# A change to a kernel

A Trainium2 kernel in Tile. Each change is traced through the code before it is run; then its result is given, and at the end why.

## The inputs

From the reference program:

~~~python
D_MODEL = 1024
BATCH = 1
SEQ = 512
DEPTH = 1
GRID_W = 64
CTX_LEN = 256
MIX_WIDTH = D_MODEL
FOURIER_HEAD_DIM = 64
FOURIER_WIDTH = MIX_WIDTH // 4
FOURIER_HEADS = FOURIER_WIDTH // FOURIER_HEAD_DIM
SSD_WIDTH = MIX_WIDTH - FOURIER_WIDTH
SSD_HEAD_DIM = 64
SSD_HEADS = SSD_WIDTH // SSD_HEAD_DIM
SSD_GROUPS = 4
SSD_STATE = 128
GROUP_STATE = SSD_GROUPS * SSD_STATE
CONV_WIDTH = 3
CHUNK = 128
D_FF = 2816
N_MOD = 9
MACARON_WEIGHT = 0.5
EPS = 1e-6
CONV_DIM = GROUP_STATE + SSD_WIDTH + GROUP_STATE
PROJ_WIDTH = FOURIER_WIDTH + SSD_WIDTH + CONV_DIM + 2 * SSD_HEADS
DEPTH_2 = 2
HEAD_DIM = 64
BLOCK = 128
ROPE_THETA = 10000.0
FOX_HEADS = 8
DSA_HEADS = 8
IDX_HEADS = 4
IDX_DIM = 64
DSA_TOPK_MAX = 256
RET_HEADS = 8
SWA_Q_HEADS = 8
SWA_KV_HEADS = 2
SWA_WINDOW = 128
N_BRANCH = 4
BRANCH_WIDTH = 8 * HEAD_DIM
N_IN = sum(COL_SIZES)
_drawn_inputs = setup_inputs
def setup_inputs(seed=0):
    out = dict(first_inputs(seed))
    for name, value in second_inputs(seed + 1).items():
        if name != "x":
            out[name + "_2"] = value
    return out
def setup_inputs(seed=0):
    import zlib
    import numpy as np
    out = dict(_drawn_inputs(seed))
    spreads = {}
    factors = {'conv_b': 2.938,
     'd_skip': 3.075,
     'forget_bias_2': 40.416,
     'ret_norm_2': 6.945,
     'attn_sinks_2': 97.107,
     'ffn_norm_2': 3.054,
     'conv_b_2': 5.849,
     'final_norm_2': 21.71}
    for name, (base, spread) in spreads.items():
        noise = np.random.default_rng([zlib.crc32(name.encode()), seed]).standard_normal(out[name].shape)
        drawn = base * np.exp(spread * noise) if base else spread * noise
        out[name] = jnp.asarray(drawn.astype(out[name].dtype))
    for name, factor in factors.items():
        out[name] = (out[name] * factor).astype(out[name].dtype)
    return out
~~~

## The kernel

This version passes the check below. Parts that the changes do not touch are left out, as marked.

~~~python
from contextlib import ExitStack
import numpy as np
import concourse.bass as bass
import concourse.tile as tile
from concourse import mybir
F32 = mybir.dt.float32
F32R = mybir.dt.float32r
BF16 = mybir.dt.bfloat16
I32 = mybir.dt.int32
AF = mybir.ActivationFunctionType
ALU = mybir.AluOpType
AX = mybir.AxisListType
PSUM = bass.MemoryType.PSUM
D = 1024
T = 512
TC = 256
KT = D // 128
FF = 2816
NF = FF // 128
EPS = 1e-6
SLOT = 1024
# ... lines 22 to 31 stand in the diff
        self.ptags = {a: b.split() for a, b in (x.split(":") for x in spec.split("/"))}
    def ps(self, kind):
        tags = self.ptags[kind]
# ... lines 35 to 49 stand in the diff
            s = slice(a, a + step)
            nc.scalar.copy(hi[:, s], raw[:, s])
            nc.vector.tensor_tensor(lo[:, s], raw[:, s], hi.bitcast(F32)[:, s], op=ALU.subtract)
        return hi, lo
    def mm_fm(self, out, parts, cols):
        nc = self.nc
        ops = []
        for (hi, lo), ldw, c0, m, h in parts:
            for k, (hh, hl) in enumerate(h):
                a = hi[:, k * ldw + c0:k * ldw + c0 + m]
                ops += [(a, hh), (a, hl)]
        for (hi, lo), ldw, c0, m, h in parts:
            ops += [(lo[:, k * ldw + c0:k * ldw + c0 + m], hh) for k, (hh, hl) in enumerate(h)]
        for i, (a, b) in enumerate(ops):
            nc.tensor.matmul(out, a, b[:, cols], start=(i == 0), stop=(i == len(ops) - 1))
    def split(self, hi, lo, src):
        self.nc.scalar.copy(hi, src)
        self.nc.vector.tensor_tensor(lo, src, hi.bitcast(F32), op=ALU.subtract)
    def rsqrt(self, pool, v, shape, q):
        nc = self.nc
        t = pool.tile(shape, I32, name="rq" + q, tag="rq" + q, bufs=2)
        y = pool.tile(shape, F32, name="ry" + q, tag="ry" + q, bufs=2)
        w = pool.tile(shape, F32, name="rw" + q, tag="rw" + q, bufs=2)
        nc.vector.tensor_scalar(t, v.bitcast(I32), 1, None, op0=ALU.logical_shift_right)
        nc.vector.tensor_scalar(y.bitcast(I32), t, -1, 0x5F3759DF, op0=ALU.mult, op1=ALU.add)
        for _ in range(3):
            nc.vector.tensor_tensor(w, y, y, op=ALU.mult)
# ... lines 77 to 92 stand in the diff
        for j in range(n // 128):
# ... lines 94 to 104 stand in the diff
            if shift is None:
                nc.scalar.copy(hh[:, cols], t)
                nc.vector.tensor_tensor(hl[:, cols], t, hh.bitcast(F32)[:, cols], op=ALU.subtract)
            else:
                b = shift[:, k:k + 1]
# ... lines 110 to 123 stand in the diff
        self.wp = es.enter_context(tc.tile_pool(name="wp", bufs=1))
        self.tmp = es.enter_context(tc.tile_pool(name="tmp", bufs=2))
        self.psum = es.enter_context(tc.tile_pool(name="psum", bufs=2, space=PSUM))
        self.pturn = {}
        self.banks("x:px s pt/m:y")
        c = self.const
# ... lines 130 to 140 stand in the diff
                for k in range(KT)]
    def v(self, name):
        a, n = VEC[name]
        return self.vec[:, a:a + n]
    def ada_setup(self):
        nc, c = self.nc, self.const
        cc = c.tile([128, KT, 2], F32, name="cc")
        nc.sync.dma_start(cc, self.I["cc"])
        sc = c.tile([128, KT, 2], F32, name="sc")
        nc.scalar.activation(sc, cc, AF.Silu)
        self.c4 = c.tile([128, KT, 4], F32R, name="c4")
        nc.scalar.copy(self.c4[:, :, 0:2], sc)
        nc.vector.tensor_tensor(self.c4[:, :, 2:4], sc, self.c4.bitcast(F32)[:, :, 0:2], op=ALU.subtract)
        self.comb = c.tile([4, 2], F32, name="comb")
        nc.scalar.dma_start(self.comb, self.I["comb"])
        self.mod = c.tile([128, 9, KT, 2], F32, name="mod")
    def ada_chunk(self, j):
        nc = self.nc
        m, q = divmod(j, 4)
        t = self.ps("a")
        ps = t[0:4, 0:256]
        for a in range(2):
            w = self.wchunk(self.I["ada_w"][j, a])
            for i in range(2):
# ... lines 165 to 179 stand in the diff
        return t
    def mod_gate(self, m, g, name, w, f):
        t = self.const.tile([128, KT], F32, name=name)
        self.nc.vector.scalar_tensor_tensor(t, self.mod[:, m, :, w], f, g, op0=ALU.mult, op1=ALU.mult)
        return t
    def ffn(self, nm, h, y, n, q, groups, pool, side=(), halves=False):
        nc = self.nc
        side = list(side)
        each = -(-len(side) // (NF - 6))
# ... lines 189 to 195 stand in the diff
            else:
                pg = self.proj(self.wchunk(gu[f, 0]), h, n)
                pu = self.proj(self.wchunk(gu[f, 1]), h, n)
            sl = self.tmp.tile([128, 512], F32, name="sl", tag="sl", bufs=2)[:, :n]
            nc.scalar.activation(sl, pg, AF.Silu)
            nc.vector.tensor_tensor(sl, sl, pu, op=ALU.mult)
            for _ in range(each):
                if side:
                    side.pop(0)()
            return sl
        def take(ct, cols, t, fi):
            if fi == 0:
                nc.scalar.copy(y[ct][:, cols], t)
            else:
                nc.vector.tensor_tensor(y[ct][:, cols], y[ct][:, cols], t, op=ALU.add)
# ... lines 211 to 236 left out
        for cols, then in groups:
# ... lines 238 to 246 left out
        nc.scalar.activation(o, ps, AF.Identity, bias=bias, scale=taps[2] if lag == 2 else taps[1])
# ... lines 248 to 254 left out
    def conv_mix(self, ps, n, t, out):
        taps = [self.v(f"cw{j}")[:, t:t + 1] for j in range(3)]
        acc = self.tmp.tile([128, 512], F32, name="sl", tag="sl", bufs=2)
        self.conv3(ps, n, taps, self.v("cb")[:, t:t + 1], acc, 1)
        self.nc.scalar.activation(out, acc[:, :n], AF.Silu)
    def to_tm(self, src, n, dst, pool=None):
# ... lines 261 to 266 left out
    def softplus(self, dtr, nt, pool, q):
# ... lines 268 to 272 left out
        nc.vector.tensor_tensor(x, dtr, self.dtb.unsqueeze(1).to_broadcast(sh), op=ALU.add)
        u = new("spu")
        nc.vector.scalar_tensor_tensor(u, x, -1.0, x, op0=ALU.mult, op1=ALU.max)
        nc.scalar.activation(u, u, AF.Exp, scale=-1.0)
# ... lines 277 to 279 left out
        nc.vector.tensor_tensor(dt, u, x, op=ALU.add)
        da = new("spa")
        nc.vector.tensor_tensor(da, dt, self.na.unsqueeze(1).to_broadcast(sh), op=ALU.mult)
        return dt, da
    def mix_setup(self):
        nc, c = self.nc, self.const
# ... lines 286 to 296 stand in the diff
                self.mm_fm(t[:, cols], [(w, m, 0, m, h)], cols)
        return out
    def proj(self, w, h, n, m=128):
        t = self.ps("x")[:m, :n]
        self.mm_fm(t, [(w, m, 0, m, h)], slice(0, n))
        return t
    def dt_proj(self, h, n, pool, q):
        nc = self.nc
        p = self.proj(self.wchunk(self.I["w_dt"], KT * 24), h, n, 24)
        d = pool.tile([24, n], F32, name="dtf" + q)
        nc.scalar.copy(d, p)
        r = pool.tile([128, n // 128, 24], F32, name="dtr" + q)
        self.to_tm(d, n, r)
        return self.softplus(r, n // 128, pool, q)
    def ctx_states(self, h, pool, hout):
        nc = self.nc
        dt, da = self.dt_proj(h, TC, pool, "c")
# ... lines 314 to 350 left out
    def fourier(self, h, pool, mixt):
        nc, I = self.nc, self.I
# ... lines 353 to 361 left out
        ws = []
# ... lines 363 to 373 left out
        for p in range(2):
# ... lines 375 to 377 left out
            for c in range(4):
                t = self.ps("m")
                nc.tensor.matmul(t[:, :256], u[:, c * 128:(c + 1) * 128], ws[p], start=True, stop=True)
                nc.vector.tensor_copy(us[:, c, p, :], t[:, :256])
        for p in range(2):
            t = self.ps("m")
            for i in range(8):
                a, c = divmod(i, 4)
# ... lines 386 to 392 stand in the diff
        xs = pool.tile([128, 4, 384], F32, name="xsT", tag="xsT", bufs=2)
        bm = pool.tile([128, 4, 256], F32, name="bmT", tag="bmT", bufs=1)
        for u in range(2):
            p = self.proj(self.wchunk(self.I["w_bm"][2 * pr + u]), h, T)
            f = pool.tile([128, T], F32, name="bmF", tag="bmF", bufs=2)
            self.conv_mix(p, T, 10 + 2 * pr + u, f)
            self.to_tm(f, T, bm[:, :, u * 128:(u + 1) * 128])
            bmF.append(f)
        for u in range(3):
            p = self.proj(self.wchunk(self.I["w_xs"][3 * pr + u]), h, T)
            f = pool.tile([128, T], F32, name="xsF", tag="xsF", bufs=2)
            self.conv_mix(p, T, 4 + 3 * pr + u, f)
            self.to_tm(f, T, xs[:, :, u * 128:(u + 1) * 128])
        for u in range(2):
            p = self.proj(self.wchunk(self.I["w_cm"][2 * pr + u]), h, T)
# ... lines 408 to 413 stand in the diff
        def heads(a):
            return a.rearrange("p (h e) -> p h e", e=64)
        hp = [[None] * 4, [None] * 4]
        for d in range(2):
            order = range(4) if d == 0 else range(3, -1, -1)
            cur = h0[d][pr]
            for i, c in enumerate(order):
                hp[d][c] = cur
# ... lines 422 to 433 left out
        for c in range(4):
# ... lines 435 to 439 left out
            for m in (self.le, self.ge):
# ... lines 441 to 443 left out
                cb.append(a)
            xd = []
            for d in range(2):
                a = pool.tile([128, 6, 64], F32, name="xd", tag="xd", bufs=4)
                nc.gpsimd.tensor_tensor(a, heads(xs[:, c, :]), col(dt[:, c, :], d), op=ALU.mult)
                xd.append(a)
            ms = []
            for g in range(2):
# ... lines 452 to 461 stand in the diff
                mm = []
                for d in range(2):
                    a = pool.tile([128, 3, 128], F32, name="mm", tag="mm", bufs=4)
                    nc.vector.tensor_tensor(a, e, cb[d][:, g, :].unsqueeze(1).to_broadcast([128, 3, 128]), op=ALU.mult)
                    mm.append(a)
                ms.append(mm)
# ... lines 468 to 473 left out
            yc = heads(yt)
# ... lines 475 to 477 left out
            for d in range(2):
                yo = self.ps("m")
                for g in range(2):
                    nc.tensor.matmul(yo[:, g * 192:(g + 1) * 192], cmF[g][:, ch], hp[d][c][:, 3 * g:3 * g + 3, :],
# ... lines 482 to 484 left out
                nc.gpsimd.tensor_tensor(yc, yc, a, op=ALU.add)
            nc.vector.tensor_tensor(y[:, c, :], y[:, c, :], yt, op=ALU.mult)
            for g in range(2):
# ... lines 488 to 543 stand in the diff
        s = slice(c * 128, (c + 1) * 128)
        for k in range(k0, k0 + nk):
            b = hi[:, (k - k0) * cw:(k - k0 + 1) * cw]
            nc.tensor.matmul(out, h[k][0][:, s], b, start=(k == 0), stop=False)
            nc.tensor.matmul(out, h[k][1][:, s], b, start=False, stop=False)
# ... lines 549 to 563 stand in the diff
        nc.vector.tensor_scalar(z, u, 2.0, None, op0=ALU.add)
        nc.vector.reciprocal(z, z)
# ... lines 566 to 568 left out
        for j in (15, 13, 11, 9, 7, 5, 3):
            nc.vector.scalar_tensor_tensor(u, u, 2.0 / j, z2, op0=ALU.add, op1=ALU.mult)
        nc.vector.scalar_tensor_tensor(u, u, 2.0, z, op0=ALU.add, op1=ALU.mult)
    def layer_setup(self, pool):
        nc, I = self.nc, self.I
# ... lines 574 to 602 left out
    def proj_tm(self, l, name, j, h, take):
        ws = [self.wchunk(self.I[f"L_{name}"][l, j, a]) for a in range(2)]
# ... lines 605 to 609 left out
    def softmax_pv(self, s, n, negm, sums, hcol, y, ycol, vs, flip):
        nc, p = self.nc, self.at
        e = p.tile([128, T], F32, name="ae", tag="ae", bufs=2)[:, :n]
        nc.scalar.activation(e, s, AF.Exp, bias=negm, scale=-1.0, accum_out=sums[:, hcol:hcol + 1])
        pt = self.ps("t")
# ... lines 615 to 624 left out
    def y_out(self, yps, rec, nh, qt, j0):
# ... lines 626 to 637 left out
        src = t[:, :nj * 128].rearrange("p (j q) -> p j q", j=nj)
        hh, hl = self.yt
        cols = slice(qt * 128, (qt + 1) * 128)
        nc.scalar.copy(hh[:, j0:j0 + nj, cols], src)
        nc.vector.tensor_tensor(hl[:, j0:j0 + nj, cols], src, hh.bitcast(F32)[:, j0:j0 + nj, cols], op=ALU.subtract)
    def dsa_index(self, l, h):
        nc, p = self.nc, self.at
        srcs = [(self.I["L_kB"][l, 0], SLOT, 128), (self.I["L_vB"][l], KT * 76, 76)]
# ... lines 646 to 655 left out
        for ps in pq:
# ... lines 657 to 722 left out
        nc.scalar.activation(u, u, AF.Exp, scale=-1.0)
# ... lines 724 to 729 left out
        ps = self.ps("m")
# ... lines 731 to 789 left out
        def take(i, ps):
            t = p.tile([128, T], F32, name="aq", tag="aq", bufs=4)
            self.rope(ps, t)
            q.append(t)
        self.proj2(l, "qD", h, take)
        return q, k, v, sk, nsk
    def swa(self, q, k, v, sk, nsk):
        nc = self.nc
        for qt in range(4):
# ... lines 799 to 802 left out
            for i in range(4):
                for b in range(2):
                    hd = i + 4 * b
# ... lines 806 to 818 left out
    def ret_proj(self, l, h):
        nc, p = self.nc, self.at
        q, k = [], []
        for nm, tag, dst in (("qC", "aq", q), ("kC", "ak", k)):
            def take(i, ps, tag=tag, dst=dst):
                t = p.tile([128, T], F32, name=tag, tag=tag, bufs=4)
                self.rope(ps, t)
                dst.append(t)
# ... lines 827 to 838 left out
    def ret(self, l, q, k, v, g):
        nc, p = self.nc, self.at
        rb = [p.tile([128, 4, 128], F32, name="rx", tag="rx", bufs=2) for _ in range(2)]
        for t in rb:
            nc.gpsimd.memset(t, 0.0)
        rn = p.tile([128, 512], F32, name="rr", tag="rr", bufs=2)
        nc.scalar.dma_start(rn, self.I["retn"][l])
        cur = None
        for c in range(4):
            ch = slice(c * 128, (c + 1) * 128)
            y = self.ps("y")
            for b in range(2):
# ... lines 851 to 856 left out
                for u in range(4):
                    hd = 2 * u + b
# ... lines 859 to 872 left out
            if c < 3:
# ... lines 874 to 879 left out
                up = self.ps("s")
# ... lines 881 to 884 left out
                for a in range(2):
                    r = slice(64 * a, 64 * a + 64)
                    src = up.rearrange("p (i e) -> p i e", i=4)[r, :, 64 * a:64 * a + 64]
# ... lines 888 to 899 left out
            sq = p.tile(sh, F32, name="aet", tag="aet", bufs=2)
# ... lines 901 to 912 left out
        for ct in cts:
# ... lines 914 to 917 left out
    def branch(self, l, n, first, cts):
        nc = self.nc
        hh, hl = self.yt
        yt = [(hh[:, j, :], hl[:, j, :]) for j in range(4)]
        for ct in cts:
            if ct % 2 == 0:
                self.wb = self.wchunk(self.I["L_br"][l, n, ct // 2])
            pb = self.ps("x")
            self.mm_fm(pb, [(self.wb, 256, (ct % 2) * 128, 128, yt)], slice(0, T))
            e, m = self.sg[n, ct], self.merged[ct]
            if first:
                nc.vector.scalar_tensor_tensor(m, e, 1.0, pb, op0=ALU.add, op1=ALU.mult)
            else:
                nc.vector.scalar_tensor_tensor(e, e, 1.0, pb, op0=ALU.add, op1=ALU.mult)
                nc.vector.tensor_tensor(m, m, e, op=ALU.add)
    def merged_branch(self, l, n, first, h, attend):
        self.gates(l, n, h, range(4))
        with self.tc.high_priority(offset=AHEAD):
            attend()
        for a in (0, 2, 4, 6):
            self.branch(l, n, first, range(a, a + 2))
            if a < 4:
                self.gates(l, n, h, range(a + 4, a + 6))
    def attention(self, l, h):
# ... lines 942 to 946 left out
        def take(i, ps):
            t = self.at.tile([128, T], F32, name="aq", tag="aq", bufs=4)
            self.rope(ps, t)
            qB.append(t)
        self.proj2(l, "qB", h, take)
# ... lines 952 to 956 left out
        self.banks("x:px s pt/m:y")
    def ffn2(self, l, h, x, groups, pool):
# ... lines 959 to 965 stand in the diff
                ps = first.pop(0) if first else self.proj(self.wchunk(up[f, u]), h, T)
                ft = f + u * NF
                o = pool.tile([128, T], F32, name=f"cv{u}", tag=f"cv{u}", bufs=2)
                self.conv3(ps, T, [vb[f"w{j}"][:, ft:ft + 1] for j in range(3)], vb["b"][:, ft:ft + 1], o, 2)
                cv.append(o)
            nc.scalar.activation(cv[0], cv[0], AF.Silu)
            nc.vector.tensor_tensor(cv[0], cv[0], cv[1], op=ALU.mult)
            return cv[0]
        def take(ct, cols, t, fi):
            nc.vector.tensor_tensor(x[ct][:, cols], x[ct][:, cols], t, op=ALU.add)
        self.ffn_down(self.I["L_dn"][l], tile_, T, "x", groups, pool, take)
    def tiles(self, pool, n, q):
        return [pool.tile([128, n], F32, name=f"{q}{k}") for k in range(KT)]
    def run(self):
        tc, nc, I = self.tc, self.nc, self.I
        H = (slice(0, 256), slice(256, 512))
# ... lines 982 to 1056 stand in the diff
            gm = self.mod_gate(5, self.v("mxpost"), "gm", 0, 1.0)
            g2 = self.mod_gate(8, self.v("f2post"), "g2", 0, 0.5)
            s2 = self.mod_scale(7, self.v("f2pre"), "s2", 0)
            def after_mix(c):
                def f():
# ... lines 1062 to 1069 stand in the diff
                def after_ffn(c):
                    def f():
                        self.post_norm_add(x, y, c, g2)
                        self.norm_split(x, c, h, self.v("an0"))
                        for k in range(KT):
                            nc.sync.dma_start(lx[0][k][:, c], x[k][:, c])
                    return f
                self.ffn("f2", h, y, T, "x", [(c, after_ffn(c)) for c in H], fp, halves=True)
            rb.close()
            self.layer_setup(es.enter_context(tc.tile_pool(name="lc", bufs=1)))
            for l in range(2):
# ... lines 1081 to 1084 left out
                with tc.tile_pool(name="at", bufs=1) as self.at:
# ... lines 1086 to 1090 left out
                with tc.tile_pool(name="mh", bufs=1) as mh:
# ... lines 1092 to 1100 left out
                def after_layer(c):
                    def f():
                        if l == 0:
                            self.norm_split(x, c, h, self.v("an1"))
                            for k in range(KT):
                                nc.sync.dma_start(lx[1][k][:, c], x[k][:, c])
                        else:
                            self.final(x, c)
                    return f
# ... lines 1110 to 1115 stand in the diff
        g = self.v("final")
        for k in range(KT):
# ... lines 1118 to 1121 left out
    cols, at = [], 0
# ... lines 1123 to 1127 left out
    return np.ascontiguousarray(np.concatenate(cols, axis=1))
# ... lines 1129 to 1144 left out
def mix_consts():
    t = np.arange(128)
    a, b = t[:, None], t[None, :]
    tri = np.stack([a > b, a < b, a <= b, a >= b, a == b], axis=1).astype(np.float32)
# ... lines 1149 to 1159 left out
    return dict(tri=tri, dft_d=dd, dft_c=np.ascontiguousarray(c), dft_s=np.ascontiguousarray(s))
# ... lines 1161 to 1163 left out
def layer_consts():
# ... lines 1165 to 1175 left out
    le = (n[:, None] <= n[None, :]).astype(np.float32)
# ... lines 1177 to 1241 left out
    ins = {k: nc.dram_tensor(k, a.shape, mybir.dt.from_np(a.dtype), kind="ExternalInput").ap()
           for k, a in arrays.items()}
# ... lines 1244 to 1248 left out
~~~

## The check

Each version is built for the chip and then run in the instruction-level simulator with its race detector on. The run must end, and the outputs must be finite and agree with the reference within bounds. A version can fail by a data race, a semaphore race, a deadlock, NaN or inf, wrong values, a read of memory that it has not written, or a refusal by the build. The simulator fills memory that was never written with NaN and refuses most reads of bytes that still belong to an earlier tile. Tile gives a tile its slot at its first write; tiles of one tag take their slots in the order in which the code first writes them, while other ready work may be reordered; a deadlock over slots is found when the kernel is built.

## Change 1, to the kernel above

~~~diff
--- before.py
+++ after.py
@@ -22,10 +22,11 @@
 FCS = (8, 8, 2, 4)
 RING = 10
 AHEAD = 400
+SUM = 4
 class K:
     def __init__(self, tc, I, O):
         self.tc, self.nc, self.I, self.O = tc, tc.nc, I, O
-        self.keep = {}
+        self.early = None
     def bcast(self, ap, n):
         return ap.to_broadcast([ap.shape[0], n])
     def banks(self, spec):
@@ -35,15 +36,18 @@
         i = self.pturn[kind] = self.pturn.get(kind, 0) + 1
         t = tags[i % len(tags)]
         return self.psum.tile([128, 512], F32, name=t, tag=t, bufs=2)
-    def wchunk(self, src, n=SLOT, parts=1, pool=None):
-        nc = self.nc
-        raw = self.wp.tile([128, SLOT], F32, name="raw", tag="raw", bufs=3)
+    def wchunk(self, src, n=SLOT, parts=1, pool=None, bufs=2):
+        nc = self.nc
+        if self.early is None:
+            raw = self.wp.tile([128, SLOT], F32, name="raw", tag="raw", bufs=3)
+        else:
+            raw = self.early.tile([128, SLOT], F32, name="eraw", tag="eraw", bufs=6)
         if pool is None:
             hi = self.wp.tile([128, SLOT], F32R, name="whi", tag="whi", bufs=4)
             lo = self.wp.tile([128, SLOT], F32R, name="wlo", tag="wlo", bufs=4)
         else:
-            hi = pool.tile([128, SLOT], F32R, name="xhi", tag="xhi", bufs=2)
-            lo = pool.tile([128, SLOT], F32R, name="xlo", tag="xlo", bufs=2)
+            hi = pool.tile([128, SLOT], F32R, name="xhi", tag="xhi", bufs=bufs)
+            lo = pool.tile([128, SLOT], F32R, name="xlo", tag="xlo", bufs=bufs)
         nc.sync.dma_start(raw[:, :n], src)
         step = n // parts
         for a in range(0, n, step):
@@ -77,16 +81,21 @@
             nc.vector.scalar_tensor_tensor(w, w, -0.5, v, op0=ALU.mult, op1=ALU.mult)
             nc.vector.scalar_tensor_tensor(y, w, 1.5, y, op0=ALU.add, op1=ALU.mult)
         return y
-    def rstd(self, tiles, cols):
+    def rstd(self, tiles, cols, run=SUM):
         nc = self.nc
         n = cols.stop - cols.start
         ps = self.ps("m")
+        acc = None
         for i, x in enumerate(tiles):
-            sq = self.tmp.tile([128, 256], F32, name="nsq", tag="nsq", bufs=4)
-            nc.scalar.activation(sq[:, :n], x[:, cols], AF.Square)
-            for j in range(n // 128):
-                nc.tensor.matmul(ps[:, j:j + 1], sq[:, j * 128:(j + 1) * 128], self.ones[:, 0:1],
-                                 start=(i == 0 and j == 0), stop=(i == KT - 1), skip_group_check=True)
+            sq = self.tmp.tile([128, 256], F32, name="nsq", tag="nsq", bufs=4)[:, :n]
+            nc.scalar.activation(sq, x[:, cols], AF.Square)
+            if i % run:
+                nc.vector.tensor_tensor(sq, sq, acc, op=ALU.add)
+            acc = sq
+            if i % run == run - 1:
+                for j in range(n // 128):
+                    nc.tensor.matmul(ps[:, j:j + 1], sq[:, j * 128:(j + 1) * 128], self.ones[:, 0:1],
+                                     start=(i == run - 1 and j == 0), stop=(i == KT - 1), skip_group_check=True)
         v = self.tmp.tile([128, 2], F32, name="nv", tag="nv", bufs=2)
         nc.vector.tensor_scalar(v, ps[:, 0:2], 1.0 / D, EPS, op0=ALU.mult, op1=ALU.add)
         r = self.rsqrt(self.tmp, v, [128, 2], "n")
@@ -94,11 +103,11 @@
             nc.tensor.matmul(ps[:, 256 + j * 128:384 + j * 128], r[:, j:j + 1].to_broadcast([128, 128]), self.ident,
                              start=True, stop=True)
         return ps[:, 256:256 + n]
-    def norm_split(self, tiles, cols, h, s, shift=None, r=None):
+    def norm_split(self, tiles, cols, h, s, shift=None, r=None, ks=range(KT)):
         nc = self.nc
         n = cols.stop - cols.start
         r = self.rstd(tiles, cols) if r is None else r
-        for k in range(KT):
+        for k in ks:
             t = self.tmp.tile([128, 256], F32, name="nt", tag="nt", bufs=2)[:, :n]
             nc.vector.scalar_tensor_tensor(t, tiles[k][:, cols], s[:, k:k + 1], r, op0=ALU.mult, op1=ALU.mult)
             hh, hl = h[k]
@@ -110,14 +119,24 @@
                 nc.scalar.activation(hh[:, cols], t, AF.Identity, bias=b, scale=1.0)
                 nc.vector.scalar_tensor_tensor(hl[:, cols], t, b, hh.bitcast(F32)[:, cols],
                                                op0=ALU.add, op1=ALU.subtract)
-    def post_norm_add(self, x, y, cols, G):
+    def post_norm_add(self, x, y, cols, G, r=None, ks=range(KT)):
         nc = self.nc
         n = cols.stop - cols.start
-        r = self.rstd(y, cols)
-        for k in range(KT):
+        r = self.rstd(y, cols) if r is None else r
+        for k in ks:
             t = self.tmp.tile([128, 256], F32, name="nt", tag="nt", bufs=2)[:, :n]
             nc.vector.scalar_tensor_tensor(t, y[k][:, cols], G[:, k:k + 1], r, op0=ALU.mult, op1=ALU.mult)
             nc.vector.tensor_tensor(x[k][:, cols], x[k][:, cols], t, op=ALU.add)
+    def norm_steps(self, x, y, c, G, h, s, shift, xd):
+        r = {}
+        def put():
+            for k in range(KT):
+                self.nc.sync.dma_start(xd[k][:, c], x[k][:, c])
+        out = [lambda: r.update(p=self.rstd(y, c))]
+        out += [lambda k=k: self.post_norm_add(x, y, c, G, r["p"], range(k, k + 2)) for k in range(0, KT, 2)]
+        out += [lambda: r.update(n=self.rstd(x, c))]
+        out += [lambda k=k: self.norm_split(x, c, h, s, shift, r["n"], range(k, k + 2)) for k in range(0, KT, 2)]
+        return out + [put]
     def setup(self, es):
         tc, nc, I = self.tc, self.nc, self.I
         self.const = es.enter_context(tc.tile_pool(name="const", bufs=1))
@@ -130,11 +149,9 @@
         self.ones = c.tile([128, 128], F32, name="ones")
         nc.vector.memset(self.ones, 1.0)
         self.tri = c.tile([128, 5, 128], F32, name="tri")
-        nc.scalar.dma_start(self.tri, I["tri"])
         self.gt, self.lt, self.le, self.ge, self.ident = (self.tri[:, j, :] for j in range(5))
         nv = I["vec"].shape[1]
         self.vec = c.tile([128, nv], F32, name="vec")
-        nc.scalar.dma_start(self.vec, I["vec"])
         self.x = []
     def hl(self, pool, n, q):
         return [(pool.tile([128, n], F32R, name=f"hh{q}{k}"), pool.tile([128, n], F32R, name=f"hl{q}{k}"))
@@ -165,15 +182,24 @@
                 for k in range(4):
                     nc.tensor.matmul(ps, self.c4[:, 4 * a + k, :], w[i][:, k * 256:(k + 1) * 256],
                                      start=(a == 0 and i == 0 and k == 0), stop=(a == 1 and i == 1 and k == 3))
-        sb = self.tmp.tile([128, 256], F32, name="nt", tag="nt", bufs=2)[:4]
-        nc.vector.tensor_copy(sb, ps)
-        for u in range(2):
-            nc.tensor.matmul(t[:, 256 + 2 * u:258 + 2 * u], sb[:, u * 128:(u + 1) * 128], self.comb,
-                             start=True, stop=True)
-        b = self.v("ada_b")[:, m * KT + 2 * q:m * KT + 2 * q + 2]
-        nc.vector.tensor_tensor(self.mod[:, m, 2 * q:2 * q + 2, :],
-                                t[:, 256:260].rearrange("p (a b) -> p a b", b=2),
-                                b.unsqueeze(2).to_broadcast([128, 2, 2]), op=ALU.add)
+        sb = self.ap.tile([4, 256], F32, name="asb", tag="asb", bufs=2)
+        nc.scalar.copy(sb, ps)
+        def end():
+            for u in range(2):
+                nc.tensor.matmul(t[:, 256 + 2 * u:258 + 2 * u], sb[:, u * 128:(u + 1) * 128], self.comb,
+                                 start=True, stop=True)
+            b = self.v("ada_b")[:, m * KT + 2 * q:m * KT + 2 * q + 2]
+            nc.vector.tensor_tensor(self.mod[:, m, 2 * q:2 * q + 2, :],
+                                    t[:, 256:260].rearrange("p (a b) -> p a b", b=2),
+                                    b.unsqueeze(2).to_broadcast([128, 2, 2]), op=ALU.add)
+        return end
+    def ada_steps(self, js):
+        ends = []
+        def step(j):
+            ends.append(self.ada_chunk(j))
+            if len(ends) > 1:
+                ends.pop(0)()
+        return [lambda j=j: step(j) for j in js] + [lambda: ends.pop(0)()]
     def mod_scale(self, m, g, name, w):
         t = self.const.tile([128, KT], F32, name=name)
         self.nc.vector.scalar_tensor_tensor(t, self.mod[:, m, :, w], 1.0, g, op0=ALU.add, op1=ALU.mult)
@@ -189,7 +215,7 @@
         gu = self.I[nm + "_gu"]
         first = []
         if halves:
-            first = self.proj_halves([(gu[f, u], SLOT, 128) for f in range(2) for u in range(2)], h)
+            first = self.proj_halves([(gu[f, u], SLOT, 128) for f in range(3) for u in range(2)], h, pool)
         def tile_(f):
             if first:
                 pg, pu = first.pop(0), first.pop(0)
@@ -286,11 +312,12 @@
         self.dtb = c.tile([128, 24], F32, name="dtb")
         nc.scalar.dma_start(self.dtb, self.I["dtb"])
         self.na = c.tile([128, 24], F32, name="na")
-        nc.scalar.dma_start(self.na, self.I["alog"])
-        nc.scalar.activation(self.na, self.na, AF.Exp)
+        a = self.tmp.tile([128, 256], F32, name="nt", tag="nt", bufs=2)[:, :24]
+        nc.scalar.dma_start(a, self.I["alog"])
+        nc.scalar.activation(self.na, a, AF.Exp)
         nc.vector.tensor_scalar(self.na, self.na, -1.0, None, op0=ALU.mult)
-    def proj_halves(self, srcs, h):
-        ws = [self.wchunk(a, n) for a, n, _ in srcs]
+    def proj_halves(self, srcs, h, pool=None):
+        ws = [self.wchunk(a, n, pool=pool if i > 3 else None) for i, (a, n, _) in enumerate(srcs)]
         out = [self.ps("x")[:m] for _, _, m in srcs]
         for cols in (slice(0, 256), slice(256, 512)):
             for w, t, (_, _, m) in zip(ws, out, srcs):
@@ -386,7 +413,7 @@
                 nc.tensor.matmul(t, us[:, c, p, a * 128:(a + 1) * 128], (cl, sl)[a][:, c, :],
                                  start=(i == 0), stop=(i == 7))
             self.split(mixt[p][0], mixt[p][1], t)
-    def ssd_pair(self, pr, h, pool, dt, dav, h0, y, sq):
+    def ssd_pair(self, pr, h, pool, dt, dav, h0, y, sq, before, after):
         nc = self.nc
         dec, ecs, tot, wst = dav
         bmF, cmF = [], []
@@ -408,6 +435,7 @@
             f = pool.tile([128, T], F32, name="cmF", tag="cmF", bufs=2)
             self.conv_mix(p, T, 2 * pr + u, f)
             cmF.append(f)
+        before()
         hd = slice(6 * pr, 6 * pr + 6)
         def col(t, d):
             return t[:, d * 12 + 6 * pr:d * 12 + 6 * pr + 6].unsqueeze(2).to_broadcast([128, 6, 64])
@@ -452,10 +480,14 @@
                 dps = self.ps("m")
                 for d in range(2):
                     v = pool.tile([128, 3, 128], F32, name="vv", tag="vv", bufs=3)
-                    for r in range(3):
-                        hh = d * 12 + 6 * pr + 3 * g + r
-                        nc.vector.tensor_scalar(v[:, r, :], (self.le, self.ge)[d], self.da[:, c, hh:hh + 1], None,
-                                                op0=ALU.mult)
+                    hh = d * 12 + 6 * pr + 3 * g
+                    if d == 0:
+                        nc.vector.tensor_tensor(v, self.le.unsqueeze(1).to_broadcast([128, 3, 128]),
+                                                self.da[:, c, hh:hh + 3].unsqueeze(2).to_broadcast([128, 3, 128]),
+                                                op=ALU.mult)
+                    else:
+                        for r in range(3):
+                            nc.scalar.mul(v[:, r, :], self.ge, self.da[:, c, hh + r:hh + r + 1])
                     nc.tensor.matmul(dps[:, :384], (self.gt, self.lt)[d], v, start=(d == 0), stop=(d == 1))
                 e = pool.tile([128, 3, 128], F32, name="ee", tag="ee", bufs=2)
                 nc.scalar.activation(e, dps[:, :384].rearrange("p (r l) -> p r l", r=3), AF.Exp)
@@ -488,56 +520,70 @@
                 junk = pool.tile([128, 192], F32, name="junk", tag="junk", bufs=1)
                 nc.scalar.activation(junk, y[:, c, g * 192:(g + 1) * 192], AF.Square,
                                      accum_out=sq[:, c, 2 * pr + g:2 * pr + g + 1])
+            if c == 2:
+                after(0)
+    def mix_begin(self, h, pool):
+        nc = self.nc
+        self.dsk = pool.tile([128, 12], F32, name="dsk")
+        nc.scalar.dma_start(self.dsk, self.I["dskip"])
+        self.gn = pool.tile([128, 4, 192], F32, name="gn")
+        nc.scalar.dma_start(self.gn, self.I["ssdn"])
+        self.dt, self.da = self.dt_proj(h, T, pool, "x")
+        t = self.ps("m")
+        pv = t[:, :288].rearrange("p (k c e) -> p k c e", k=3, c=4)
+        for c in range(4):
+            for d in range(2):
+                s = slice(d * 12, d * 12 + 12)
+                nc.tensor.matmul(pv[:, 0, c, s], (self.gt, self.lt)[d], self.da[:, c, s], start=True, stop=True)
+                nc.tensor.matmul(pv[:, 1, c, s], (self.le, self.ge)[d], self.da[:, c, s], start=True, stop=True)
+            nc.tensor.matmul(pv[:, 2, c, :], self.ones, self.da[:, c, :], start=True, stop=True)
+        dav = pool.tile([128, 3, 4, 24], F32, name="dav")
+        nc.scalar.activation(dav, pv, AF.Exp)
+        wst = pool.tile([128, 4, 24], F32, name="wst")
+        nc.vector.tensor_tensor(wst, dav[:, 0], self.dt, op=ALU.mult)
+        self.davs = (dav[:, 0], dav[:, 1], dav[:, 2], wst)
+        self.ys = [pool.tile([128, 4, 384], F32, name=f"y{pr}") for pr in range(2)]
+        self.mix_z(0, h)
+    def mix_z(self, pr, h):
+        nc = self.nc
+        ts = [self.ps("x")[:, :384] for _ in range(4)]
+        for j in range(4):
+            w = self.wchunk(self.I["w_z"][pr, j], 2 * 384)
+            for c in range(4):
+                self.mm_tm(ts[c], w, h, c, 384, 2 * j, 2)
+        for c in range(4):
+            nc.scalar.activation(self.ys[pr][:, c, :], ts[c], AF.Silu)
     def mix(self, h, mixt, h0):
         nc, tc = self.nc, self.tc
+        ys, gn = self.ys, self.gn
         with tc.tile_pool(name="ssd", bufs=1) as pool:
-            self.dsk = pool.tile([128, 12], F32, name="dsk")
-            nc.scalar.dma_start(self.dsk, self.I["dskip"])
-            gn = pool.tile([128, 4, 192], F32, name="gn")
-            nc.scalar.dma_start(gn, self.I["ssdn"])
-            dt, self.da = self.dt_proj(h, T, pool, "x")
-            t = self.ps("m")
-            pv = t[:, :288].rearrange("p (k c e) -> p k c e", k=3, c=4)
-            for c in range(4):
-                for d in range(2):
-                    s = slice(d * 12, d * 12 + 12)
-                    nc.tensor.matmul(pv[:, 0, c, s], (self.gt, self.lt)[d], self.da[:, c, s], start=True, stop=True)
-                    nc.tensor.matmul(pv[:, 1, c, s], (self.le, self.ge)[d], self.da[:, c, s], start=True, stop=True)
-                nc.tensor.matmul(pv[:, 2, c, :], self.ones, self.da[:, c, :], start=True, stop=True)
-            dav = pool.tile([128, 3, 4, 24], F32, name="dav")
-            nc.scalar.activation(dav, pv, AF.Exp)
-            wst = pool.tile([128, 4, 24], F32, name="wst")
-            nc.vector.tensor_tensor(wst, dav[:, 0], dt, op=ALU.mult)
-            davs = (dav[:, 0], dav[:, 1], dav[:, 2], wst)
             sq = pool.tile([128, 4, 4], F32, name="sq")
-            ys = []
-            for pr in range(2):
-                y = pool.tile([128, 4, 384], F32, name=f"y{pr}")
-                ts = [self.ps("x")[:, :384] for _ in range(4)]
-                for j in range(4):
-                    w = self.wchunk(self.I["w_z"][pr, j], 2 * 384)
-                    for c in range(4):
-                        self.mm_tm(ts[c], w, h, c, 384, 2 * j, 2)
-                for c in range(4):
-                    nc.scalar.activation(y[:, c, :], ts[c], AF.Silu)
-                self.ssd_pair(pr, h, pool, dt, davs, h0, y, sq)
-                ys.append(y)
-                rs = pool.tile([128, 4, 2], F32, name="rs", tag="rs", bufs=2)
-                nc.vector.tensor_scalar(rs, sq[:, :, 2 * pr:2 * pr + 2], 1.0 / 192, EPS, op0=ALU.mult, op1=ALU.add)
-                rs = self.rsqrt(pool, rs, [128, 4, 2], "g")
-                for c in range(4):
-                    for g in range(2):
-                        s = slice(g * 192, (g + 1) * 192)
-                        nc.vector.scalar_tensor_tensor(y[:, c, s], y[:, c, s], rs[:, c, g:g + 1],
-                                                       gn[:, 2 * pr + g, :], op0=ALU.mult, op1=ALU.mult)
+            before = lambda: None
             for pr in range(2):
                 y = ys[pr]
-                for u in range(3):
-                    t = self.ps("m")
-                    for c in range(4):
-                        nc.tensor.transpose(t[:, c * 128:(c + 1) * 128], y[:, c, u * 128:(u + 1) * 128], self.ident)
-                    i = 2 + 3 * pr + u
-                    self.split(mixt[i][0], mixt[i][1], t)
+                if pr:
+                    self.mix_z(pr, h)
+                def after(c0, pr=pr, y=y):
+                    cs = slice(c0, c0 + 2)
+                    rs = pool.tile([128, 2, 2], F32, name="rs", tag="rs", bufs=2)
+                    nc.vector.tensor_scalar(rs, sq[:, cs, 2 * pr:2 * pr + 2], 1.0 / 192, EPS, op0=ALU.mult, op1=ALU.add)
+                    rs = self.rsqrt(pool, rs, [128, 2, 2], "g")
+                    for c in range(2):
+                        for g in range(2):
+                            s = slice(g * 192, (g + 1) * 192)
+                            nc.vector.scalar_tensor_tensor(y[:, c0 + c, s], y[:, c0 + c, s], rs[:, c, g:g + 1],
+                                                           gn[:, 2 * pr + g, :], op0=ALU.mult, op1=ALU.mult)
+                    cols = slice(c0 * 128, c0 * 128 + 256)
+                    for u in range(3):
+                        t = self.ps("m")[:, :256]
+                        for c in range(2):
+                            nc.tensor.transpose(t[:, c * 128:(c + 1) * 128], y[:, c0 + c, u * 128:(u + 1) * 128],
+                                                self.ident)
+                        i = 2 + 3 * pr + u
+                        self.split(mixt[i][0][:, cols], mixt[i][1][:, cols], t)
+                self.ssd_pair(pr, h, pool, self.dt, self.davs, h0, y, sq, before, after)
+                before = lambda after=after: after(2)
+            before()
     def mm_tm(self, out, w, h, c, cw, k0, nk):
         nc = self.nc
         hi, lo = w
@@ -549,15 +595,18 @@
         for k in range(k0, k0 + nk):
             b = lo[:, (k - k0) * cw:(k - k0 + 1) * cw]
             nc.tensor.matmul(out, h[k][0][:, s], b, start=False, stop=(k == KT - 1))
-    def out_proj(self, src, h, groups, take):
-        for ct in range(4):
-            take(ct, slice(0, T), self.proj(self.wchunk(src[ct]), h, T))
-        ws = [self.wchunk(src[4 + j]) for j in range(4)]
+    def out_proj(self, src, h, groups, take, pool=None):
+        ws = []
+        for ct in range(KT):
+            if pool is None and ct < 4:
+                take(ct, slice(0, T), self.proj(self.wchunk(src[ct]), h, T))
+            else:
+                ws.append(self.wchunk(src[ct], pool=pool if ct > 3 else None, bufs=4))
         for cols, then in groups:
-            for j in range(4):
+            for j, w in enumerate(ws):
                 t = self.ps("x")[:, :cols.stop - cols.start]
-                self.mm_fm(t, [(ws[j], 128, 0, 128, h)], cols)
-                take(4 + j, cols, t)
+                self.mm_fm(t, [(w, 128, 0, 128, h)], cols)
+                take(KT - len(ws) + j, cols, t)
             then()
     def log1p_exp(self, u, z, z2):
         nc = self.nc
@@ -959,7 +1008,7 @@
         nc = self.nc
         vb = {**{f"w{j}": self.v(f"L{l}w{j}") for j in range(3)}, "b": self.v(f"L{l}b")}
         up = self.I["L_up"][l]
-        first = self.proj_halves([(up[f, u], SLOT, 128) for f in range(2) for u in range(2)], h)
+        first = self.proj_halves([(up[f, u], SLOT, 128) for f in range(3) for u in range(2)], h, pool)
         def tile_(f):
             cv = []
             for u in range(2):
@@ -982,75 +1031,53 @@
         with ExitStack() as es:
             self.setup(es)
             self.banks("x:px s/m:pt y/a:px s")
-            self.ada_setup()
             h = self.hl(es.enter_context(tc.tile_pool(name="hp", bufs=1)), T, "x")
             xd = tc.dram_tile([KT, 128, T], F32, name="xd0")
-            rm = ExitStack()
-            hp = rm.enter_context(tc.tile_pool(name="hcp", bufs=1, side="right"))
-            hc = self.hl(hp, TC, "c")
+            cc = slice(0, TC)
+            rh = ExitStack()
+            hc = self.hl(rh.enter_context(tc.tile_pool(name="hcp", bufs=1, side="right")), TC, "c")
             ra = ExitStack()
             xa = ra.enter_context(tc.tile_pool(name="xa", bufs=1, side="right"))
             x, y = self.tiles(xa, T, "xa"), self.tiles(xa, T, "ya")
-            for k in range(KT):
-                nc.scalar.dma_start(x[k], I["xT"][k])
-            cc = slice(0, TC)
-            with tc.tile_pool(name="xc0", bufs=1) as cp:
-                xc = self.tiles(cp, TC, "xc")
-                for k in range(KT):
-                    nc.scalar.dma_start(xc[k], I["cT"][k])
-                r = [self.rstd(x, c) for c in H]
-                rc = self.rstd(xc, cc)
-                for q in range(4):
-                    self.ada_chunk(q)
-                    self.ada_chunk(4 + q)
-                s = [self.mod_scale(1, self.v("f1pre"), f"s1{w}", w) for w in range(2)]
-                for i, c in enumerate(H):
-                    self.norm_split(x, c, h, s[0], self.mod[:, 0, :, 0], r[i])
-                self.norm_split(xc, cc, hc, s[1], self.mod[:, 0, :, 1], rc)
+            with tc.tile_pool(name="st", bufs=1) as self.ap:
+                with tc.high_priority(offset=AHEAD):
+                    self.ada_setup()
+                    self.start(self.ap, x, h, H)
             self.banks("x:px s pt/m:y/a:y")
-            K1 = {}
-            def later():
-                K1["g"] = [self.mod_gate(2, self.v("f1post"), f"g1{w}", w, 0.5) for w in range(2)]
-                K1["s"] = [self.mod_scale(4, self.v("mxpre"), f"sm{w}", w) for w in range(2)]
-            def after(c):
-                def f():
-                    if not K1:
-                        later()
-                    self.post_norm_add(x, y, c, K1["g"][0])
-                    self.norm_split(x, c, h, K1["s"][0], self.mod[:, 3, :, 0])
-                    for k in range(KT):
-                        nc.sync.dma_start(xd[k][:, c], x[k][:, c])
-                return f
-            with tc.tile_pool(name="ffa", bufs=1) as fp:
-                self.ffn("f1", h, y, T, "x", [(c, after(c)) for c in H], fp,
-                         [lambda j=j: self.ada_chunk(j) for j in range(8, 36)])
-            ra.close()
+            with tc.tile_pool(name="ffa", bufs=1) as self.ap:
+                self.ffn("f1", h, y, T, "x", [(c, lambda: None) for c in H], self.ap,
+                         [lambda: self.ctx_norm(self.ap, hc)] + self.ada_steps(range(8, 36)))
             self.mix_setup()
-            with tc.tile_pool(name="cp", bufs=1) as cp:
+            g1 = [self.mod_gate(2, self.v("f1post"), f"g1{w}", w, 0.5) for w in range(2)]
+            sm = [self.mod_scale(4, self.v("mxpre"), f"sm{w}", w) for w in range(2)]
+            with tc.tile_pool(name="cp", bufs=1) as cp, tc.tile_pool(name="ffc", bufs=1) as fp:
                 xc, yc = self.tiles(cp, TC, "xc"), self.tiles(cp, TC, "yc")
-                hd = self.hl(cp, TC, "d")
                 for k in range(KT):
                     nc.scalar.dma_start(xc[k], I["cT"][k])
                 def after_ctx():
-                    self.post_norm_add(xc, yc, cc, K1["g"][1])
-                    self.norm_split(xc, cc, hd, K1["s"][1], self.mod[:, 3, :, 1])
-                with tc.tile_pool(name="ffc", bufs=1) as fp:
-                    self.ffn("f1", hc, yc, TC, "c", [(cc, after_ctx)], fp)
-                rm.close()
-                rn = ExitStack()
-                mp = rn.enter_context(tc.tile_pool(name="mp", bufs=1, side="right"))
-                hout = [[mp.tile([128, 6, 64], F32, name=f"h0{d}{p}") for p in range(2)] for d in range(2)]
-                mixt = [(mp.tile([128, T], F32R, name=f"mh{i}"), mp.tile([128, T], F32R, name=f"ml{i}"))
-                        for i in range(2)] + h[2:]
-                self.banks("x:px s/m:pt y")
-                with tc.tile_pool(name="fop", bufs=1) as fp:
+                    self.post_norm_add(xc, yc, cc, g1[1])
+                    self.norm_split(xc, cc, hc, sm[1], self.mod[:, 3, :, 1])
+                steps = []
+                for c in H:
+                    steps += self.norm_steps(x, y, c, g1[0], h, sm[0], self.mod[:, 3, :, 0], xd)
+                self.ffn("f1", hc, yc, TC, "c", [(cc, after_ctx)], fp, steps)
+            ra.close()
+            rn = ExitStack()
+            mp = rn.enter_context(tc.tile_pool(name="mp", bufs=1))
+            hout = [[mp.tile([128, 6, 64], F32, name=f"h0{d}{p}") for p in range(2)] for d in range(2)]
+            mixt = [(mp.tile([128, T], F32R, name=f"mh{i}"), mp.tile([128, T], F32R, name=f"ml{i}"))
+                    for i in range(2)] + h[2:]
+            self.banks("x:px s/m:pt y")
+            with tc.tile_pool(name="ssa", bufs=1) as sp:
+                with tc.tile_pool(name="fop", bufs=1) as fp, tc.tile_pool(name="csp", bufs=1) as gp:
+                    self.mix_begin(h, sp)
+                    self.ctx_states(hc, gp, hout)
                     self.fourier(h, fp, mixt)
-                with tc.tile_pool(name="csp", bufs=1) as fp:
-                    self.ctx_states(hd, fp, hout)
-            self.mix(h, mixt, hout)
+                rh.close()
+                self.mix(h, mixt, hout)
             self.banks("x:px s pt/m:y")
             rb = ExitStack()
-            xb = rb.enter_context(tc.tile_pool(name="xb", bufs=1))
+            xb = rb.enter_context(tc.tile_pool(name="xb", bufs=1, side="right"))
             x, y = self.tiles(xb, T, "xb"), self.tiles(xb, T, "yb")
             for k in range(KT):
                 nc.sync.dma_start(x[k], xd[k])
@@ -1062,8 +1089,9 @@
                     self.post_norm_add(x, y, c, gm)
                     self.norm_split(x, c, h, s2, self.mod[:, 6, :, 0])
                 return f
-            self.out_proj(I["w_out"], mixt, [(c, after_mix(c)) for c in H],
-                          lambda ct, c, t: nc.scalar.copy(y[ct][:, c], t))
+            with tc.tile_pool(name="wo", bufs=1) as wo:
+                self.out_proj(I["w_out"], mixt, [(c, after_mix(c)) for c in H],
+                              lambda ct, c, t: nc.scalar.copy(y[ct][:, c], t), wo)
             rn.close()
             lx = [tc.dram_tile([KT, 128, T], F32, name=f"xd{l + 1}") for l in range(2)]
             with tc.tile_pool(name="ffb", bufs=1) as fp:
@@ -1110,6 +1138,67 @@
                 with tc.tile_pool(name="ffl", bufs=1) as fp:
                     self.ffn2(l, h, x, [(c, after_layer(c)) for c in H], fp)
                 rx.close()
+    def start(self, pool, x, h, H):
+        nc = self.nc
+        for k in range(KT):
+            nc.sync.dma_start(x[k], self.I["xT"][k])
+        nc.sync.dma_start(self.tri, self.I["tri"])
+        nc.sync.dma_start(self.vec, self.I["vec"])
+        self.early = pool
+        self.s1 = [self.const.tile([128, KT], F32, name=f"s1{w}") for w in range(2)]
+        sq = self.start_squares(pool, x)
+        ends = [[self.ada_chunk(q), self.ada_chunk(4 + q)] for q in range(2)]
+        self.start_norm(pool, x, sq)
+        for q in range(4):
+            for f in ends[q]:
+                f()
+            ks = slice(2 * q, 2 * q + 2)
+            for w in range(2):
+                nc.vector.scalar_tensor_tensor(self.s1[w][:, ks], self.mod[:, 1, ks, w], 1.0, self.v("f1pre")[:, ks],
+                                               op0=ALU.add, op1=ALU.mult)
+            for k in (2 * q, 2 * q + 1):
+                t = pool.tile([128, T], F32, name="st", tag="st", bufs=2)
+                nc.scalar.activation(t, self.xr[k], AF.Identity, bias=self.mod[:, 0, k, 0:1], scale=self.s1[0][:, k:k + 1])
+                self.split(h[k][0], h[k][1], t)
+            if q < 2:
+                ends.append([self.ada_chunk(q + 2), self.ada_chunk(q + 6)])
+        self.early = None
+    def start_squares(self, pool, x):
+        nc = self.nc
+        acc = None
+        for k in range(KT):
+            sq = pool.tile([128, T], F32, name="ssq", tag="ssq", bufs=3)
+            nc.scalar.activation(sq, x[k], AF.Square)
+            if acc is not None:
+                nc.vector.tensor_tensor(sq, sq, acc, op=ALU.add)
+            acc = sq
+        return acc
+    def start_norm(self, pool, x, acc):
+        nc = self.nc
+        ps = self.ps("m")
+        for j in range(4):
+            nc.tensor.matmul(ps[:, j:j + 1], acc[:, j * 128:(j + 1) * 128], self.ones[:, 0:1], start=True, stop=True)
+        v = pool.tile([128, 4], F32, name="sv")
+        nc.vector.tensor_scalar(v, ps[:, 0:4], 1.0 / D, EPS, op0=ALU.mult, op1=ALU.add)
+        rt = self.rsqrt(pool, v, [128, 4], "s")
+        r = self.ps("m")
+        for j in range(4):
+            nc.tensor.matmul(r[:, j * 128:(j + 1) * 128], rt[:, j:j + 1].to_broadcast([128, 128]), self.ident,
+                             start=True, stop=True)
+        self.xr = []
+        for k in range(KT):
+            self.xr.append(pool.tile([128, T], F32, name=f"xr{k}"))
+            nc.gpsimd.tensor_tensor(self.xr[k], x[k], r, op=ALU.mult)
+    def ctx_norm(self, pool, hc):
+        nc = self.nc
+        cc = slice(0, TC)
+        xc = []
+        for a in range(2):
+            t = pool.tile([128, SLOT], F32, name="xhi", tag="xhi", bufs=2)
+            for k in range(4):
+                xc.append(t[:, k * TC:(k + 1) * TC])
+                nc.sync.dma_start(xc[-1], self.I["cT"][4 * a + k])
+        self.norm_split(xc, cc, hc, self.s1[1], self.mod[:, 0, :, 1])
     def final(self, x, c):
         nc = self.nc
         r = self.rstd(x, c)
~~~

### Trace

1. Inventory, in order.
- `SUM = 4`; `self.early` replaces `self.keep`.
- `wchunk`: raw staging comes from tag `raw` (3 slots) or `eraw` (6 slots, early pool); `xhi`/`xlo` get a `bufs` argument.
- `rstd`: squares are summed in runs of 4 on VectorE, with matmuls only at the end of a run, in tag `nsq`.
- `norm_split`, `post_norm_add`: a `ks` argument, and `r` for `post_norm_add`. New `norm_steps`.
- `setup`: DMAs of `tri` and `vec` removed. `ada_chunk` copies into `asb` and returns `end`; new `ada_steps`.
- `proj_halves`: six chunks, the last two in `pool`. `mix_setup`: `alog` staged in `nt`.
- `ssd_pair`: `before`/`after`; `vv` built by a VectorE broadcast or by ScalarE. `mix` split into `mix_begin`, `mix_z`, `mix`.
- `out_proj`: weights optionally in pool `wo`.
- `run`: new pools `st`, `ffa`, `ffc`, `ssa`, and new sides.
- New `start`, `start_squares`, `start_norm`, `ctx_norm`, touching x, `xr`, `ssq`, and PSUM tags pt/y.

2. `wchunk`. With `early` set, `eraw` [128, 1024] F32 is written by `nc.sync.dma_start(raw[:, :n], src)` before the copies that read it. `self.early = pool` comes before the first `ada_chunk` and `self.early = None` after the last, both inside the life of `st`. No stale pool is used.

3. `rstd`, by hand. i=0: sq0, acc=sq0, and 0%4 = 0, so no add and no matmul. i=1: sq1 += sq0. i=3: sq3 holds the sum of 0..3; 3%4 == 3, so a matmul with start = (i == 3 and j == 0). i=4: fresh. i=7: sq7 = sum of 4..7, matmul with start False, stop True. Column 1 at i=3 has start False: the j=0 start cleared the bank's bits, so column 1 overwrites, and at i=7 both accumulate. Values are the same as before. An add reads only the preceding tile of four `nsq` slots, so rotation does not block it.

4. `tri` and `vec`: who writes them now? `nc.sync.dma_start(self.tri, self.I["tri"])` and the same for `vec` in `start`. The first readers are `self.ident` in `start_norm` and `self.v("ada_b")` in `end`, both later in the code. `self.ones` is still set by memset in `setup`. Closed for both names.

5. `ada_chunk` PSUM slots in `start`. Kind "a" is `px s`, two slots each, four in all. `ends = [[self.ada_chunk(q), self.ada_chunk(4 + q)] for q in range(2)]` takes all four. q=0 runs both ends of entry 0, releasing one px and one s, then adds chunks 2 and 6. q=1 runs entry 1, then adds 3 and 7. q=2 and q=3 run the rest. No waiting cycle. `asb` has 2 slots and four chunks are opened before the first `end`: the third `asb` write waits for a reader that is `end` of chunk 0. Could that block? The order of chunks is 0, 4, 1, 5. The copy `nc.scalar.copy(sb, ps)` of chunk 1 is the third `asb` tile and needs the release of the first, whose last readers are matmuls traced after `start_norm`.

6. Following that question. The first tile's readers are the `end` matmuls of chunk 0, needing `sb` and `comb` and writing columns 256:260 of its own tile, already held. They depend on neither chunk 1 nor `start_norm` by data. But the scheduler works from ready instructions: chunk 1's ScalarE copy waits for a slot while TensorE may go on to `end` 0, as other ready work may be reordered. Chunks 1 and 5 weight splits use `whi`/`wlo` with 4 slots; each chunk uses 4 (a, i), and their matmuls do not depend on the `asb` copy. The PE chain can proceed. No cycle is shown by the printed lines, though this place is tight.

7. `start_norm`, operand by operand. `ps = self.ps("m")` takes four one-column matmuls of K=128; each is its own group with start True, complete in itself. `v` reads PSUM on VectorE, legal. `rt` is SBUF. `r = self.ps("m")` is a PSUM tile, since `ps` returns `self.psum.tile([128, 512], F32, ...)` and `psum` is opened with `space=PSUM`. The matmuls fill its 512 columns, 2 KiB, one bank.

8. Who reads `r`? `nc.gpsimd.tensor_tensor(self.xr[k], x[k], r, op=ALU.mult)`. The engine is named explicitly as GpSimd, and in1 is the PSUM tile itself with no SBUF copy between. The Trainium skill (PSUM, third rule) states that GpSimd has no PSUM port and that an op of it with a PSUM operand fails the back end's verifier. It happens for every k in 0..7 and unconditionally. The printed gpsimd calls of the older code, such as `nc.gpsimd.tensor_tensor(yc, yc, a, op=ALU.add)` and the `xd` product, name SBUF tiles or `xs`/`dt` views. So this is an operand the hardware rules forbid.

9. Rest of `start`. `self.s1` slices written for `ks` are read for k in `ks`. `mod[:, 1, ks]` with q needs chunk 4+q (m=1), and `mod[:, 0]` needs chunk q; both ends run first. `ctx_norm` uses `self.s1[1]`, complete by then. Its `xhi` tag is shared with the later `proj_halves` tiles; both are 4 KiB wide.

10. `ada_steps` in the ffn. Kind "a" and "m" are both tag y with two slots. Step j opens its tile, then closes the previous one: at most two are open. The last lambda closes the final one. Down-projection allocation lines are left out.

11. `norm_steps`. `r["p"]` is held over four steps, then `r["n"]` over four; at the changeover one y slot suffices beside another. `put` writes `xd`, read by `nc.sync.dma_start(x[k], xd[k])` later; Tile tracks the DRAM tile.

12. `ssd_pair`. `nc.scalar.mul(v[:, r, :], self.ge, self.da[...])` takes a [128,1] scalar, as an ACTIVATE scale may be. `after(0)` runs at c == 2, when y for c 0 and 1 and `sq[:, 0:2]` are written. `after(2)` runs in the next pair's `before()` or at the end, covering 2 and 3. `mixt` columns c0*128..+256 are covered twice, 512 in all. But `mixt[2:]` is `h[2:]`.

13. Does `mixt = ... + h[2:]` destroy h while still needed? With pr=0, `after(0)` writes `mixt[2..4]`, which is h[2], h[3], h[4], columns 0:256: entries 0 and 1 are the two new tiles and entries 2.. are h[2:], so index 2 is h[2]. Then pr=1 calls `mix_z(1, h)` and projections from h, all reading h[2..4] as input. Formerly every transpose ran after both pairs. So values would be wrong: `mix_z(1, h)` reads overwritten h. This is a second, certain fault on any version that reaches simulation.

14. Pool order. Right side: `hcp`, then `xa`; `ra` closes first, `rh` later, then `xb` opens. Left: `mp`, `ssa`, `fop`, `csp` nested; `wo` closes before `rn`. No disorder.

15. Weighing. Step 8 is met when the kernel is built, before any simulation; step 13 would appear only afterwards, as wrong values. The forecast is a refusal by the build over the GpSimd read of PSUM in `start_norm`.

Verdict before the run: the build refuses it (chance of passing: 2 in 100).

### Result

The version was refused by the build.

~~~text
ValueError: I-330 (InstTensorTensor): ins[1], tensor 'pt_324', is in PSUM, which the Pool engine (nc.gpsimd) cannot read or write, and the compiler refuses it. Issue this instruction on nc.vector or nc.scalar, or give it a tensor in SBUF
  line 1335, in kernel: K(tc, ins, out).run()
  line 1045, in run: self.start(self.ap, x, h, H)
  line 1151, in start: self.start_norm(pool, x, sq)
  line 1191, in start_norm: nc.gpsimd.tensor_tensor(self.xr[k], x[k], r, op=ALU.mult)
~~~

## Trying a fix

Step 8 found this fault: `ins[1]`, tensor `pt_324`, is its PSUM tile `r`, refused at line 1191. VectorE can read it in place. Step 13's overwritten h is mended too: pair 0's `after` calls move to `before()`, past pair 1's projections, without more SBUF.

~~~diff
--- before.py
+++ after.py
@@ -521,5 +521,5 @@
                 nc.scalar.activation(junk, y[:, c, g * 192:(g + 1) * 192], AF.Square,
                                      accum_out=sq[:, c, 2 * pr + g:2 * pr + g + 1])
-            if c == 2:
+            if c == 2 and pr:
                 after(0)
     def mix_begin(self, h, pool):
@@ -583,5 +583,5 @@
                         self.split(mixt[i][0][:, cols], mixt[i][1][:, cols], t)
                 self.ssd_pair(pr, h, pool, self.dt, self.davs, h0, y, sq, before, after)
-                before = lambda after=after: after(2)
+                before = lambda after=after, starts=(2,) if pr else (0, 2): [after(c0) for c0 in starts]
             before()
     def mm_tm(self, out, w, h, c, cw, k0, nk):
@@ -1189,5 +1189,5 @@
         for k in range(KT):
             self.xr.append(pool.tile([128, T], F32, name=f"xr{k}"))
-            nc.gpsimd.tensor_tensor(self.xr[k], x[k], r, op=ALU.mult)
+            nc.vector.tensor_tensor(self.xr[k], x[k], r, op=ALU.mult)
     def ctx_norm(self, pool, hc):
         nc = self.nc
~~~

The product now has one SBUF and one PSUM input on VectorE, which is legal. Pair 0 writes h[2] to h[4] only after pair 1 has read h; pair 1 writes h[5] to h[7] later still. No tile is added. The risks are faults the refusal hid: the SBUF total of `st` beside `xa`, or the two `asb` slots with four open chunks. A pass is somewhat more likely than not. Chance of passing: 66 in 100.

The patched version passed the check.

The pass confirms that `nc.vector` may take `r` from PSUM and that two `asb` slots and the SBUF total build; the patched version was not run on a chip. The product fault is cured for the check. The `after` hunk was not tested alone. In "pair 0's `after` calls move", only `after(0)` moves: `after(2)` already stood in `before`. Given up: the `xr` product on GpSimd and pair 0's early split.

## Why change 1 failed

The deciding rule is that GpSimd can neither read nor write PSUM; the Trainium skill's PSUM page gives it as the third rule. Before the change `norm_split` and `post_norm_add` consumed the result of `rstd` on `nc.vector`, which may read PSUM, at most one tensor input per instruction.

For the reuse of `h[2:]` the rule is that a tile may take new contents only after the last read, in program order, that needs its old contents. Tile keeps that order as written and cannot restore lost input. The old `mix` made its transposes after both pairs.

On a chip. The build refuses this version, so no program exists and nothing reaches a chip.

The trace in hindsight. The forecast was right; step 8 decided it. Step 1 is false in calling `ffa` and `ffc` new pools: the old `run` opens both, and only `st`, `ssa` and `wo` are new. In step 2 "the last" can only mean the last call in `start`: `ada_steps` calls `ada_chunk` again later, with `early` None. Step 6 is unclear in "each chunk uses 4 (a, i)": `wchunk` is called once per `a`, so a chunk takes two `whi` and two `wlo` tiles. Step 9 is false in "the later `proj_halves` tiles": the `ffn` call in pool `ffa` leaves `halves` False, so `proj_halves` is not called there. Step 6's doubt about two `asb` slots is settled by the patched version, which keeps that order and builds. Step 13's overwrite of `h[2]` to `h[4]` follows from the code, but no run showed it by itself; the patched version lacks it. Step 10 says itself that it touches left-out lines.

To carry over. When a change puts work on `nc.gpsimd`, trace each operand to the pool that made it: a tile returned by a helper such as `ps` is in PSUM, so the work belongs on VectorE or ScalarE, or needs a copy to SBUF by one of them first.
